# A change to a kernel

A Trainium2 kernel in raw Bass. Each change is traced through the code before it is run; then its result is given, and at the end why.

## The inputs

From the reference program:

~~~python
D_MODEL = 2048
BATCH = 1
SEQ = 512
DEPTH = 1
GLA_HEADS = 4
GLA_DK = 128
GLA_DV = 256
GLA_RANK = 16
GLA_GATE_NORM = 16.0
GLA_CHUNK = 64
SWA_HEADS = 16
SWA_KV_HEADS = 2
SWA_HEAD_DIM = 64
WINDOW = 128
ROPE_THETA = 10000.0
D_FF = 5632
CONV_WIDTH = 3
EPS = 1e-6
NEG_INF = -1e30
GLA_QK_W = GLA_HEADS * GLA_DK
GLA_V_W = GLA_HEADS * GLA_DV
SWA_Q_W = SWA_HEADS * SWA_HEAD_DIM
SWA_KV_W = SWA_KV_HEADS * SWA_HEAD_DIM
MIX_WIDTH = GLA_V_W + SWA_Q_W
IN_SPLITS = (GLA_QK_W, GLA_QK_W, GLA_V_W, GLA_V_W, GLA_RANK, SWA_Q_W, SWA_KV_W, SWA_KV_W)
IN_WIDTH = GLA_QK_W * 2 + GLA_V_W * 2 + GLA_RANK + SWA_Q_W + SWA_KV_W * 2
kernel_name = "hymba_gla_swa_sink_convffn"
_drawn_inputs = setup_inputs
def setup_inputs(seed: int = 0) -> dict:
    key = jax.random.key(seed)
    ks = jax.random.split(key, 18)
    f32 = jnp.float32
    def nrm(k, shape, scale):
        return jax.random.normal(k, shape, dtype=f32) * scale
    x = jax.random.normal(ks[0], (BATCH, SEQ, D_MODEL), dtype=f32)
    offset = jax.random.randint(ks[1], (BATCH, 1), 0, 1024, dtype=jnp.int32)
    positions = offset + jnp.arange(SEQ, dtype=jnp.int32)[None, :]
    return {
        "x": x,
        "positions": positions,
        "attn_norm": 1.0 + nrm(ks[2], (DEPTH, D_MODEL), 0.02),
        "w_in": nrm(ks[3], (DEPTH, D_MODEL, IN_WIDTH), D_MODEL ** -0.5),
        "w_a_up": nrm(ks[4], (DEPTH, GLA_RANK, GLA_QK_W), GLA_RANK ** -0.5),
        "b_a_up": nrm(ks[5], (DEPTH, GLA_QK_W), 0.1),
        "gla_norm": 1.0 + nrm(ks[6], (DEPTH, GLA_DV), 0.02),
        "sinks": nrm(ks[7], (DEPTH, SWA_HEADS), 0.5),
        "w_out": nrm(ks[8], (DEPTH, MIX_WIDTH, D_MODEL), MIX_WIDTH ** -0.5),
        "ffn_norm": 1.0 + nrm(ks[9], (DEPTH, D_MODEL), 0.02),
        "w_gate": nrm(ks[10], (DEPTH, D_MODEL, D_FF), D_MODEL ** -0.5),
        "w_up": nrm(ks[11], (DEPTH, D_MODEL, D_FF), D_MODEL ** -0.5),
        "conv_w": nrm(ks[12], (DEPTH, CONV_WIDTH, D_FF), CONV_WIDTH ** -0.5),
        "conv_b": nrm(ks[13], (DEPTH, D_FF), 0.01),
        "w_down": nrm(ks[14], (DEPTH, D_FF, D_MODEL), D_FF ** -0.5),
        "final_norm": 1.0 + nrm(ks[15], (D_MODEL,), 0.02),
    }
def setup_inputs(seed=0):
    import zlib
    import numpy as np
    out = dict(_drawn_inputs(seed))
    spreads = {}
    factors = {'attn_norm': 3.042,
     'b_a_up': 2.957,
     'gla_norm': 6.344,
     'sinks': 64.0,
     'ffn_norm': 3.981,
     'conv_b': 30.061,
     'final_norm': 7.564}
    for name, (base, spread) in spreads.items():
        noise = np.random.default_rng([zlib.crc32(name.encode()), seed]).standard_normal(out[name].shape)
        drawn = base * np.exp(spread * noise) if base else spread * noise
        out[name] = __import__('jax').numpy.asarray(drawn.astype(out[name].dtype))
    for name, factor in factors.items():
        out[name] = (out[name] * factor).astype(out[name].dtype)
    return out
~~~

## The kernel

This version passes the check below. Parts that the changes do not touch are left out, as marked.

~~~python
from contextlib import ExitStack
import numpy as np
import concourse.bass as bass
from concourse import mybir
F32 = mybir.dt.float32
F32R = mybir.dt.float32r
I32 = mybir.dt.int32
U32 = mybir.dt.uint32
ALU = mybir.AluOpType
ACT = mybir.ActivationFunctionType
AX = mybir.AxisListType
P = 128
SEQ, DM = 512, 2048
TT = SEQ // P
KT = DM // P
NW = 512
QC = 4
GH, DK, DV, RANK, CH = 4, 128, 256, 16, 64
NCH = SEQ // CH
SH, KVH, HD, WIN = 16, 2, 64, 128
THETA, EPS, NEG = 10000.0, 1e-6, -1e30
DFF = 5632
FB = DFF // NW
FT = DFF // P
C_GQ, C_GK, C_GV, C_GG = 0, 512, 1024, 2048
C_GA = 3072
C_SQ = C_GA + RANK
C_SK = C_SQ + SH * HD
SMALL = RANK + 2 * KVH * HD
Q_KQ = 4
Q_REST = Q_KQ + 8
Q_OUT = 36
Q_FFN = Q_OUT + 16
Q_LOOP = Q_FFN + 8
Q_LAST = Q_LOOP + 12 * (FB - 1)
Q_END = Q_LAST + 4
S_PREP = 64
S_GLA = 72
S_KROPE = 84
S_QROPE = (97, 113)
S_SWA = 106
UNITS = KVH * TT * 4
R_ATTN, R_FFN, R_GN, R_BA, R_ALL = 0, 16, 32, 34, 38
TWO_PI = 6.283185307179586
# ... lines 45 to 47 left out
MAGIC = 12582912.0
PI_IN = 3.1415925
Y_ACT = 768
def unit_of(u):
    return u // 16, (u % 16) // 4, 4 * (u // 16) + u % 4
def loaded(q):
    return 16 * (q // 2 + 1) + 32 * min(q // 2 + 1, 2)
def build(nc, x, positions, attn_norm, w_in, w_a_up, b_a_up, gla_norm, sinks, w_out, ffn_norm,
# ... lines 56 to 58 left out
    def place(name, shape, dt=F32, at=None):
        size = 4 * int(np.prod(shape[1:]))
        off = top[0] if at is None else at
        if at is None:
            top[0] += (size + 31) // 32 * 32
        return nc.alloc_sbuf_tensor_at(name, shape, dt, offset=off), off
# ... lines 65 to 88 left out
    rB, _ = place("rstd_bcast", [P, SEQ])
# ... lines 90 to 107 left out
    S, _ = place("S", [P, 2, DV])
# ... lines 109 to 118 left out
    posb, _ = place("posb", [P, SEQ], I32, at=o_g + 8192)
    kraw, _ = place("kraw", [P, SEQ], at=o_p)
    gsil, _ = place("gsil", [P, 4, SEQ], at=o_g + 16 * SEQ)
    conv, _ = place("conv", [P, 2, SEQ], at=o_g + 4 * SEQ)
# ... lines 123 to 126 left out
    psA = ctx.enter_context(nc.psum_tensor("psA", [P, 4, 512], F32))
    psB = ctx.enter_context(nc.psum_tensor("psB", [P, 4, 512], F32))
    ps = (psA, psB)
    def sem(name):
        return ctx.enter_context(nc.semaphore(name))
# ... lines 132 to 143 left out
    a_ready, a_turned, alow_ready = sem("a_ready"), sem("a_turned"), sem("alow_ready")
    rb_done, rb_ready = sem("rb_done"), sem("rb_ready")
    silu_scaled, conv_done = sem("silu_scaled"), sem("conv_done")
    g_scaled, hg_ready, y_act = sem("g_scaled"), sem("hg_ready"), sem("y_act")
    u_turned, u_hi, u_lo = sem("u_turned"), sem("u_hi"), sem("u_lo")
    proj_done, proj_free = sem("proj_done"), sem("proj_free")
    z_done, z_abs, z_exp, z_ln, z_min, z_la = (sem(n) for n in ("z_done", "z_abs", "z_exp", "z_ln", "z_min", "z_la"))
    bcum, e_pos, e_neg, to_last, e_last, e_dec = (sem(n) for n in ("bcum", "e_pos", "e_neg", "to_last", "e_last", "e_dec"))
# ... lines 152 to 157 left out
    den, rden, p_ready, p_turned, pT_ready, pv_done, so_ready = (
        sem(n) for n in ("den", "rden", "p_ready", "p_turned", "pT_ready", "pv_done", "so_ready"))
    gate_silu, gla_mixed = sem("gate_silu"), sem("gla_mixed")
    mix_hi, mix_lo = sem("mix_hi"), sem("mix_lo")
    bank_done, bank_free = sem("bank_done"), sem("bank_free")
    conv_in, conv_mid, silu_done, h_hi, h_lo = (sem(n) for n in ("conv_in", "conv_mid", "silu_done", "h_hi", "h_lo"))
    gain_loaded, y_ready, stored = sem("gain_loaded"), sem("y_ready"), sem("stored")
    w_in_r = w_in.rearrange("o (c p) n -> p (o c) n", p=P)
    w_out_r = w_out.rearrange("o (c p) n -> p (o c) n", p=P)
    w_gate_r = w_gate.rearrange("o (c p) n -> p (o c) n", p=P)
    w_up_r = w_up.rearrange("o (c p) n -> p (o c) n", p=P)
    w_down_r = w_down.rearrange("o (c p) n -> p (o c) n", p=P)
    x_r = x.rearrange("o (t p) d -> p (o t) d", p=P)
    out_r = out.rearrange("o (t p) d -> p (o t) d", p=P)
    groups = [(C_GV, "v"), (C_GV + NW, "v"), (C_SQ, "sq"), (C_SQ + NW, "sq"), (C_GG, "gg"), (C_GG + NW, "gg")]
    def pf_after(G):
        return 3 + 4 * G
    def quad(t, slot, width=NW):
        return t[:, slot, 0:QC * width].rearrange("p (c n) -> p c n", c=QC)
    def proj_full(eng, G, f):
        if f < 3:
            eng.wait_ge(proj_done, 2 + 3 * (G - 1) + f + 1)
        else:
            eng.wait_ge(quad_used, 4 * G + 4)
    def bank_full(eng, g, f, q_last):
        if f < 3:
            eng.wait_ge(bank_done, 3 * g + f + 1)
        else:
            eng.wait_ge(quad_used, q_last + 1)
    block = ctx.enter_context(nc.Block())
    @block.sync
    def _(sp):
        def load(q, src, slot, first=False):
            sp.lower_ap_dma(src)
            if not first:
                sp.wait_ge(lo_done, q - 1)
            sp.dma_start(quad(raw, slot), src).then_inc(raw_loaded[slot], 16)
        def load_narrow(q):
            if q >= 2:
                sp.wait_ge(lo_done, q - 1)
            dst = quad(raw, q % 2, SMALL)
            rows = w_in_r[:, QC * q:QC * q + QC, :]
            for to, col, n in ((0, C_SK, P), (P, C_GA, RANK), (P + RANK, C_SK + P, P)):
                sp.dma_start(dst[:, :, to:to + n], rows[:, :, col:col + n]).then_inc(raw_loaded[q % 2], 16)
        for n in range(4):
# ... lines 203 to 212 left out
            if n < 2:
                load_narrow(n)
        for q in range(2, Q_KQ):
            load_narrow(q)
        with sp.Fori(0, 2) as i:
            for j in range(4):
                load(Q_KQ + 4 * i + j, w_in_r[:, QC * j:QC * j + QC, bass.ds(C_GK - NW * i, NW)], j % 2)
        for n, (col, _) in enumerate(groups):
            for j in range(4):
# ... lines 222 to 245 left out
    def _(pool):
        steps = [0]
        def step(ins):
            steps[0] += 1
            ins.then_inc(pool_step, 1)
            pool.wait_ge(pool_step, steps[0])
# ... lines 252 to 272 left out
        def inverse_root(n, val, res):
            pool.wait_ge(ms_ready, n + 1)
            pool.tensor_tensor(res, val, mhalf[:, 0:1], ALU.pow).then_inc(rstd_ready, 1)
# ... lines 276 to 286 left out
        def scale_silu(b):
            for j in range(4):
                pool.wait_ge(silu_done, 4 * b + j + 1)
                pool.tensor_tensor(sg[:, j, :], sg[:, j, :], rB[:, :], ALU.mult).then_inc(silu_scaled, 1)
        pool.wait_ge(rb_ready, 2)
        scale_silu(0)
        with pool.Fori(1, FB) as b:
# ... lines 294 to 297 left out
                pool.wait_ge(sq_sum, 32 + TT * n + t + 1)
                col = slice(NW * n, NW * n + NW)
                pool.tensor_tensor(hres[:, t, col], hres[:, t, col], fgain[:, col], ALU.mult).then_inc(hg_ready, 1)
        for t in range(TT):
            inverse_root(2 * TT + t, ms[:, t:t + 1], rstd[:, t:t + 1])
    @block.scalar
    def _(act):
        def split_hi(q, slot, n=QC * NW, used=True):
            act.wait_ge(raw_loaded[slot], loaded(q) if isinstance(q, int) else 8 * (q - slot) + 80)
            if used:
                act.wait_ge(quad_used, q - 1)
            act.activation(whi[:, slot, 0:n], raw[:, slot, 0:n], ACT.Copy).then_inc(hi_done, 1)
        def square_sum(t, n, count, j):
            if not isinstance(count, int) or count >= 2:
                act.wait_ge(sq_sum, count - 1)
            act.activation(junk[:, j, :], hres[:, t, NW * n:NW * n + NW], ACT.Square,
                           accum_out=ss[:, t, n:n + 1]).then_inc(sq_sum, 1)
        def u_split_hi(r, ft):
            act.wait_ge(u_turned, KT * r + ft + 1)
            act.activation(ahi[:, (ft, (8 + ft) % KT)[r], :], psB[:, ft % 4, :], ACT.Copy,
                           scale=pc[:, (R_ATTN, R_FFN)[r] + ft:(R_ATTN, R_FFN)[r] + ft + 1]).then_inc(u_hi, 1)
        split_hi(0, 0, QC * SMALL, used=False)
        act.wait_ge(cols_ready, 2)
        for ft in range(KT):
            u_split_hi(0, ft)
            if ft % 4 == 0:
                act.wait_ge(x_loaded[ft // 4], 16)
            square_sum(ft % 4, ft // 4, ft, ft % 2)
            if ft == 3:
                split_hi(1, 1, QC * SMALL, used=False)
            if ft in (8, 12):
                split_hi(ft // 4, ft // 4 % 2, QC * SMALL)
        def gla_prep(h, k):
            if k == 0:
                act.wait_ge(z_done, h + 1)
                act.activation(t1[:, :], psB[:, 0, :], ACT.Abs, bias=pc[:, R_BA + h:R_BA + h + 1]).then_inc(z_abs, 1)
                act.wait_ge(z_abs, h + 1)
                act.activation(t1[:, :], t1[:, :], ACT.Exp, scale=-1.0).then_inc(z_exp, 1)
                act.wait_ge(z_exp, h + 1)
                act.activation(t1[:, :], t1[:, :], ACT.Ln, bias=1.0).then_inc(z_ln, 1)
            if k == 2:
                act.wait_ge(bcum, h + 1)
                act.activation(t1[:, :], bc[:, :], ACT.Exp, scale=1.0 / 16).then_inc(e_pos, 1)
                act.activation(t2[:, :], bc[:, :], ACT.Exp, scale=-1.0 / 16).then_inc(e_neg, 1)
                last = bc[:, :].rearrange("p (n c) -> p n c", c=CH)[:, :, CH - 1:CH].rearrange("p n c -> p (n c)")
                if h >= 2:
                    act.wait_ge(s_ready, 7 * (h - 1))
                act.activation(dec[:, h % 2, :], last, ACT.Exp, scale=1.0 / 16).then_inc(e_dec, 1)
            if k == 3:
                act.wait_ge(to_last, h + 1)
                act.activation(t3[:, :], t3[:, :], ACT.Exp, scale=1.0 / 16).then_inc(e_last, 1)
            if k == 4:
                act.wait_ge(kd_turned, h + 1)
                act.activation(kdT[:, h % 2, :, :], psB[:, 0, :].rearrange("p (t d) -> p t d", d=DK), ACT.Copy)\
                   .then_inc(kd_ready, 1)
        def gla_square(m):
            act.wait_ge(o_done, m + 1)
            if m >= 2:
                act.wait_ge(o_turned, m - 1)
                act.wait_ge(o_ms, m - 1)
            act.activation(on[:, m % 2, :], psB[:, 2, 0:DV], ACT.Square, accum_out=g_ss[:, m % 2:m % 2 + 1]).then_inc(o_sq, 1)
        def gla_norm_out(m):
            act.wait_ge(o_rstd, m + 1)
            act.activation(on[:, m % 2, :], psB[:, 2, 0:DV], ACT.Copy, scale=g_rs[:, m % 2:m % 2 + 1]).then_inc(o_norm, 1)
        def swa_exp(u):
            w = unit_of(u)[1] > 0
            c0 = 0 if w else WIN
            act.wait_ge(negm, u + 1)
            for e in range(2):
                act.activation(prob[:, u % 3, e, c0:], prob[:, u % 3, e, c0:], ACT.Exp,
                               bias=s_small[:, u % 3, 1, e:e + 1], scale=HD ** -0.5,
                               accum_out=s_small[:, u % 3, 3, e:e + 1]).then_inc(p_exp, 1)
            act.wait_ge(sinkm, u + 1)
            act.activation(s_small[:, u % 3, 2, :], s_small[:, u % 3, 2, :], ACT.Exp).then_inc(sink_exp, 1)
        def swa_pT(u):
            a = 0 if unit_of(u)[1] else 2
            act.wait_ge(p_turned, u + 1)
            if u >= 2:
                act.wait_ge(pv_done, u - 1)
            act.activation(pT[:, u % 2, a:, :], psB[:, 2, :].rearrange("p (a q) -> p a q", q=P)[:, a:, :], ACT.Copy)\
               .then_inc(pT_ready, 1)
        def swa_out(u):
            _, n, tile = unit_of(u)
            act.wait_ge(pv_done, u + 1)
            act.activation(sq[:, tile, P * n:P * n + P], psB[:, 3, 0:P], ACT.Copy)\
               .then_inc(so_ready, 1)
        def extras(s):
            m = s - S_GLA
            if 0 <= m < 8 * GH and m % 2 == 1:
                gla_square(m // 2)
                gla_norm_out(m // 2)
# ... lines 389 to 397 left out
        def gate_silu_part(g):
            for f in range(4 * g, 4 * g + 4):
                act.wait_ge(g_scaled, f + 1)
                act.activation(gsil[:, f % 4, :], gsil[:, f % 4, :], ACT.Silu).then_inc(gate_silu, 1)
# ... lines 402 to 410 left out
        for n, (_, kind) in enumerate(groups):
            for j in range(4):
# ... lines 413 to 415 left out
                for s in range(4 * q, 4 * q + 4):
                    if s == 4 * Q_REST + 16 * n + 15 and kind == "v":
                        for f in range(4):
                            proj_full(act, 3 + n, f)
                            act.activation(v[:, f, NW * n:NW * n + NW], psA[:, f, :], ACT.Copy, scale=rstd[:, f:f + 1])\
                               .then_inc(proj_free, 1)
                    extras(s)
        split_hi(Q_OUT, 0)
# ... lines 424 to 426 left out
        def mix_tile(m):
            kt = (8 + m) % KT
            if kt >= 8:
                act.activation(ahi[:, kt, :], sq[:, kt - 8, :], ACT.Copy).then_inc(mix_hi, 1)
            else:
                act.wait_ge(gla_mixed, kt + 1)
                act.activation(ahi[:, kt, :].rearrange("p (t c) -> p t c", t=TT), v[:, :, P * kt:P * kt + P], ACT.Copy)\
                   .then_inc(mix_hi, 1)
# ... lines 435 to 440 left out
        def h_square(n, t):
            act.wait_ge(bank_free, 4 * n + t + 1)
            act.wait_ge(sq_sum, 16 + 4 * n + t - 1)
            act.activation(junk[:, t % 2, :], hres[:, t, bass.ts(n, NW)], ACT.Square,
                           accum_out=ss[:, t, bass.ds(n, 1)]).then_inc(sq_sum, 1)
# ... lines 446 to 452 left out
        for ft in range(12):
# ... lines 454 to 457 left out
        for ft in range(12, KT):
# ... lines 459 to 463 left out
        def gate_in(b, j, g):
            act.wait_ge(bank_free, 4 * g + j + 1)
            if not isinstance(b, int) or b or j >= 2:
                act.wait_ge(silu_done, 4 * b + j - 1)
            act.activation(conv[:, j % 2, :], gate[:, j % 2, :], ACT.Identity, scale=cw[:, 2, bass.ds(4 * b + j, 1)],
                           bias=cw[:, 3, bass.ds(4 * b + j, 1)]).then_inc(conv_in, 1)
        def gate_silu_out(b, j):
            act.wait_ge(conv_done, 4 * b + j + 1)
            act.activation(sg[:, j, :], conv[:, j % 2, :], ACT.Silu).then_inc(silu_done, 1)
        def gate_evac(b, g, first=False):
            if not first:
                act.wait_ge(h_lo, 4 * b)
            gate_in(b, 0, g)
            for j in range(4):
                if j < 3:
                    gate_in(b, j + 1, g)
                gate_silu_out(b, j)
        def hidden_hi(b, g):
            for j in range(4):
                act.wait_ge(bank_free, 4 * g + j + 1)
                act.activation(hT_hi[:, j, :], sg[:, j, :], ACT.Copy).then_inc(h_hi, 1)
        split_hi(Q_FFN + 4, 0)
        split_hi(Q_FFN + 5, 1)
        gate_evac(0, 4, first=True)
        for j in range(2, 4):
            split_hi(Q_FFN + 4 + j, j % 2)
        split_hi(Q_LOOP, 0)
        with act.Fori(1, FB) as b:
            q0 = Q_LOOP - 12 + 12 * b
            g0 = 6 * b
            split_hi(q0 + 1, 1)
            hidden_hi(b - 1, g0 - 1)
            for j in range(1, 4):
                split_hi(q0 + j + 1, (j + 1) % 2)
            split_hi(q0 + 5, 1)
            gate_evac(b, g0)
            for j in range(5, 12):
                split_hi(q0 + j + 1, (j + 1) % 2)
        hidden_hi(FB - 1, 6 * FB - 1)
        for n in range(4):
            if n < 3:
                split_hi(Q_LAST + n + 1, (n + 1) % 2)
            if n >= 1:
                for t in range(TT):
# ... lines 508 to 517 left out
    def _(dve):
        setups = [0]
        def step(ins):
            setups[0] += 1
            ins.then_inc(setup_step, 1)
            dve.wait_ge(setup_step, setups[0])
        def split_lo(q, slot, n=QC * NW):
            dve.wait_ge(hi_done, q + 1)
            dve.tensor_tensor(wlo[:, slot, 0:n], raw[:, slot, 0:n], whi[:, slot, 0:n].bitcast(F32), ALU.subtract)\
               .then_inc(lo_done, 1)
        def mean_square(r, t, count, with_diag=True):
            dve.wait_ge(sq_sum, count)
            dve.tensor_reduce(ms[:, t:t + 1], ss[:, t, :], AX.X, ALU.add).then_inc(ms_step, 1)
            dve.wait_ge(ms_step, TT * r + t + 1)
            dve.tensor_scalar(ms[:, t:t + 1], ms[:, t:t + 1], 1.0 / DM, EPS, ALU.mult, ALU.add).then_inc(ms_ready, 1)
        def make_diag(r, t):
            dve.wait_ge(rstd_ready, TT * r + t + 1)
            if r:
                dve.wait_ge(rb_done, r)
            dve.tensor_scalar(diag[:, t, :], ident[:, :], rstd[:, t:t + 1], None, ALU.mult).then_inc(diag_ready, 1)
        def u_split_lo(r, ft):
            g = (R_ATTN, R_FFN)[r] + ft
            dve.wait_ge(u_hi, KT * r + ft + 1)
            to = (ft, (8 + ft) % KT)[r]
            dve.scalar_tensor_tensor(out=alo[:, to, :], in0=psB[:, ft % 4, :], scalar=pc[:, g:g + 1],
                                     in1=ahi[:, to, :].bitcast(F32), op0=ALU.mult, op1=ALU.subtract).then_inc(u_lo, 1)
        def spread_rstd(r):
            for t in range(TT):
                make_diag(r, t)
            dve.wait_ge(rb_done, r + 1)
            dve.tensor_copy(rB[:, :], psB[:, 0, :]).then_inc(rb_ready, 1)
        dve.wait_ge(rows_turned, 3)
        dve.tensor_copy(pc[:, :], psA[:, 0, 0:R_ALL]).then_inc(cols_ready, 1)
        dve.tensor_copy(cw[:, :, :], psA[:, 0, 64:64 + 4 * FT].rearrange("p (a f) -> p a f", a=4)).then_inc(cols_ready, 1)
        split_lo(0, 0, QC * SMALL)
        dve.wait_ge(cols_ready, 2)
        for ft in range(KT):
            u_split_lo(0, ft)
            if ft == 3:
                split_lo(1, 1, QC * SMALL)
            if ft in (8, 12):
                split_lo(ft // 4, ft // 4 % 2, QC * SMALL)
        split_lo(4, 0)
        for t in range(TT):
            mean_square(0, t, 12 + t + 1)
        spread_rstd(0)
        def gla_prep(h, k):
            kh, qh = kq[:, h, :], kq[:, 4 + h, :]
            if k == 0:
                dve.wait_ge(z_abs, h + 1)
                if h >= 1:
                    dve.wait_ge(e_neg, h)
                dve.tensor_scalar(t2[:, :], psB[:, 0, :], pc[:, R_BA + h:R_BA + h + 1], 0.0, ALU.add, ALU.min).then_inc(z_min, 1)
            if k == 1:
                dve.wait_ge(z_min, h + 1)
                dve.wait_ge(z_ln, h + 1)
                dve.tensor_tensor(t2[:, :], t2[:, :], t1[:, :], ALU.subtract).then_inc(z_la, 1)
                dve.wait_ge(z_la, h + 1)
                dve.tensor_tensor_scan(bc[:, :], keep[:, :], t2[:, :], 0.0, ALU.mult, ALU.add).then_inc(bcum, 1)
            if k == 2:
                dve.wait_ge(bcum, h + 1)
                if h >= 1:
                    dve.wait_ge(kd_turned, h)
                b3 = bc[:, :].rearrange("p (n c) -> p n c", c=CH)
                dve.tensor_tensor(t3[:, :].rearrange("p (n c) -> p n c", c=CH),
                                  b3[:, :, CH - 1:CH].broadcast_to([P, NCH, CH]), b3, ALU.subtract).then_inc(to_last, 1)
            if k == 3:
                dve.wait_ge(e_pos, h + 1)
                dve.scalar_tensor_tensor(out=qh, in0=qh, scalar=DK ** -0.5, in1=t1[:, :], op0=ALU.mult, op1=ALU.mult).then_inc(q_e, 1)
                dve.wait_ge(e_last, h + 1)
                dve.tensor_tensor(t3[:, :], t3[:, :], kh, ALU.mult).then_inc(k_d, 1)
                dve.wait_ge(e_neg, h + 1)
                dve.tensor_tensor(kh, kh, t2[:, :], ALU.mult).then_inc(k_e, 1)
        def gla_scores(m):
            dve.wait_ge(st_done, m + 1)
            if m >= 2:
                dve.wait_ge(gla_mm, m - 1)
            dve.copy_predicated(sT[:, m % 2, :], gla_mask[:, :].bitcast(U32), psB[:, 1, 0:P])\
               .then_inc(st_ready, 1)
        def gla_state(h, n):
# ... lines 598 to 602 left out
            if n == 0:
                if h >= 1:
                    dve.wait_ge(o_done, TT * h)
                dve.tensor_copy(new, kv).then_inc(s_ready, 1)
            else:
                dve.wait_ge(e_dec, h + 1)
                dve.wait_ge(s_ready, 7 * h + n)
                dve.scalar_tensor_tensor(out=new, in0=S[:, n % 2, :], scalar=dec[:, h % 2, n:n + 1], in1=kv,
                                         op0=ALU.mult, op1=ALU.add).then_inc(s_ready, 1)
        def gla_ms(m):
            dve.wait_ge(o_sq, m + 1)
            if m >= 2:
                dve.wait_ge(o_rstd, m - 1)
            dve.tensor_scalar(g_ms[:, m % 2:m % 2 + 1], g_ss[:, m % 2:m % 2 + 1], 1.0 / DV, EPS, ALU.mult, ALU.add).then_inc(o_ms, 1)
        def gla_out(m):
            h, c = m // TT, m % TT
            dve.wait_ge(o_turned, m + 1)
            for j in range(2):
                ins = dve.tensor_scalar(v[:, c, DV * h + P * j:DV * h + P * j + P], psB[:, 0, P * j:P * j + P],
                                        pc[:, R_GN + j:R_GN + j + 1], None, ALU.mult)
            ins.then_inc(o_ready, 1)
        rope_steps = [0]
        def rope(src, part):
            if part == 0:
                for a in range(0, P, 64):
                    dve.tensor_tensor(rtmp[a:a + 32, :], src[a + 32:a + 64, :], sinT[a + 32:a + 64, :], ALU.mult)
                    ins = dve.tensor_tensor(rtmp[a + 32:a + 64, :], src[a:a + 32, :], sinT[a:a + 32, :], ALU.mult)
                rope_steps[0] += 1
                ins.then_inc(rope_step, 1)
                dve.wait_ge(rope_step, rope_steps[0])
            else:
                rope_steps[0] += 1
                dve.tensor_tensor(src, src, cosT[:, :], ALU.mult).then_inc(rope_step, 1)
                dve.wait_ge(rope_step, rope_steps[0])
                return dve.tensor_tensor(src, src, rtmp[:, :], ALU.add)
        def swa_max(u):
            i, n, tile = unit_of(u)
            c0 = 0 if n else WIN
            k = s_small[:, u % 3, :, :]
            dve.wait_ge(sc_done, u + 1)
# ... lines 643 to 650 left out
            dve.scalar_tensor_tensor(out=k[:, 1, :], in0=k[:, 0, :], scalar=-HD ** -0.5, in1=nsink[:, hs],
                                     op0=ALU.mult, op1=ALU.min).then_inc(negm, 1)
            dve.wait_ge(negm, u + 1)
            dve.tensor_tensor(k[:, 2, :], sink_b[:, hs], k[:, 1, :], ALU.add).then_inc(sinkm, 1)
        def swa_norm(u):
            c0 = 0 if unit_of(u)[1] else WIN
            k = s_small[:, u % 3, :, :]
            dve.wait_ge(p_exp, 2 * u + 2)
            dve.wait_ge(sink_exp, u + 1)
            dve.tensor_tensor(k[:, 3, :], k[:, 3, :], k[:, 2, :], ALU.add).then_inc(den, 1)
            dve.wait_ge(den, u + 1)
            dve.reciprocal(k[:, 4, :], k[:, 3, :]).then_inc(rden, 1)
            dve.wait_ge(rden, u + 1)
            for e in range(2):
                ins = dve.tensor_scalar(prob[:, u % 3, e, c0:], prob[:, u % 3, e, c0:], k[:, 4, e:e + 1], None, ALU.mult)
            ins.then_inc(p_ready, 1)
        def extras(s):
            m = s - S_GLA
            if 0 <= m < 8 * GH:
                gla_state(m // 8, m % 8)
            if -1 <= m < 8 * GH - 1 and m % 2 == 1:
                gla_scores((m + 1) // 2)
            if 0 <= m < 8 * GH and m % 2 == 1:
                gla_ms(m // 2)
            if 0 <= m - 2 < 8 * GH and m % 2 == 1:
                gla_out((m - 2) // 2)
            if 0 <= s - S_SWA < UNITS:
# ... lines 678 to 682 left out
            if k == 0:
                dve.wait_ge(proj_free, 1)
                dve.wait_ge(trig_ready, 2)
                rope(kraw[:, :], 0)
            if k == 1:
                ins = rope(kraw[:, :], 1)
                rope_steps[0] += 1
                ins.then_inc(rope_step, 1)
                dve.wait_ge(rope_step, rope_steps[0])
                for i in range(KVH):
                    for a in range(0, P, HD):
                        ins = dve.tensor_copy(kdup[a:a + HD, i, :], kraw[HD * i:HD * i + HD, :])
                ins.then_inc(k_ready, 1)
            for g in range(2):
                k = s - S_QROPE[g]
                if 0 <= k < 8:
                    f = 4 * g + k // 2
                    if k == 0:
                        dve.wait_ge(proj_free, pf_after(4 + g + 1))
                    if k % 2 == 0:
                        if f:
                            dve.wait_ge(q_ready, f)
                        rope(sq[:, f, :], 0)
                    else:
                        rope(sq[:, f, :], 1).then_inc(q_ready, 1)
        proj_full(dve, 0, 0)
        dve.wait_ge(rb_ready, 1)
        dve.tensor_tensor(kraw[:, :], psA[:, 0, :], rB[:, :], ALU.mult).then_inc(proj_free, 1)
        for m in range(2):
            proj_full(dve, 0, (1, 3)[m])
            both = psA[:, 1 + m, 0:2 * (RANK + P)].rearrange("p (t n) -> p t n", t=2)
            r = rstd[:, 2 * m:2 * m + 2].rearrange("p (t o) -> p t o", o=1)
            dve.tensor_tensor(atok[:, 2 * m:2 * m + 2, :], both[:, :, 0:RANK], r.broadcast_to([P, 2, RANK]), ALU.mult).then_inc(a_ready, 1)
            dve.tensor_tensor(sv[:, 2 * m:2 * m + 2, :], both[:, :, RANK:], r.broadcast_to([P, 2, P]), ALU.mult).then_inc(proj_free, 1)
        split_lo(5, 1)
        dve.wait_ge(a_turned, 1)
        dve.tensor_copy(alow[:, :], psB[0:RANK, 1, :]).then_inc(alow_ready, 1)
        dve.wait_ge(small_loaded, 64)
        step(dve.tensor_scalar(ang[:, :], posb[:, :], trig_sb[:, 0:1], None, ALU.mult))
        step(dve.tensor_scalar(turns[:, :], ang[:, :], 1.0 / TWO_PI, MAGIC, ALU.mult, ALU.add))
        step(dve.tensor_scalar(turns[:, :], turns[:, :], -MAGIC, None, ALU.add))
        for part in (TP1, TP2, TP3):
            step(dve.scalar_tensor_tensor(out=ang[:, :], in0=turns[:, :], scalar=-part, in1=ang[:, :],
                                          op0=ALU.mult, op1=ALU.add))
        dve.tensor_scalar(ang[:, :], ang[:, :], PI_IN, -PI_IN, ALU.min, ALU.max).then_inc(sin_in, 1)
        dve.tensor_scalar(nsink[:, :], sink_b[:, :], -1.0, None, ALU.mult).then_inc(trig_ready, 1)
        dve.wait_ge(sin_out, 2)
        step(dve.scalar_tensor_tensor(out=cosT[:, :], in0=cosT[:, :], scalar=-2.0, in1=cosT[:, :],
                                      op0=ALU.mult, op1=ALU.mult))
        dve.tensor_scalar(cosT[:, :], cosT[:, :], 1.0, None, ALU.add).then_inc(trig_ready, 1)
        with dve.Fori(0, 2) as i:
            for j in range(1, 4):
                split_lo(Q_KQ + 1 + 4 * i + j, (j + 1) % 2)
            for f in range(4):
                proj_full(dve, i + 1, f)
                dve.tensor_tensor(kq[:, bass.ds(4 * i + f, 1), :].rearrange("p a s -> p (a s)"), psA[:, f, :], rB[:, :],
                                  ALU.mult).then_inc(proj_free, 1)
            split_lo(Q_KQ + 5 + 4 * i, 1)
        def gate_scale(g, f):
            proj_full(dve, 7 + g, f)
            if g:
                dve.wait_ge(gla_mixed, f + 1)
            else:
                dve.wait_ge(o_turned, GH * TT)
            dve.tensor_tensor(gsil[:, f, :], psA[:, f, :], rB[:, :], ALU.mult).then_inc(g_scaled, 1)
        def mix_gate(f):
            dve.wait_ge(gate_silu, f + 1)
            tile = v[:, :, P * f:P * f + P]
            dve.tensor_tensor(tile, tile, gsil[:, f % 4, :].rearrange("p (t c) -> p t c", t=TT), ALU.mult).then_inc(gla_mixed, 1)
        for n, (_, kind) in enumerate(groups):
            for j in range(4):
                q = Q_REST + 4 * n + j
                for s in range(4 * q, 4 * q + 4):
                    if 0 <= s - S_SWA - 1 < UNITS:
                        swa_norm(s - S_SWA - 1)
                    if Q_REST < q < Q_OUT - 1 and s == 4 * q:
                        split_lo(q + 1, (j + 1) % 2)
                    if s == 4 * Q_REST + 16 * n + 15:
                        for f in range(4):
                            if kind == "sq":
                                proj_full(dve, 3 + n, f)
                                dve.tensor_tensor(sq[:, 4 * (n - 2) + f, :], psA[:, f, :], rB[:, :], ALU.mult).then_inc(proj_free, 1)
                            elif n == 4:
                                gate_scale(0, f)
                    extras(s)
        split_lo(Q_OUT, 0)
        for f in range(4):
            mix_gate(f)
        def mix_tile(m):
            kt = (8 + m) % KT
            dve.wait_ge(mix_hi, m + 1)
            if kt >= 8:
                dve.tensor_tensor(alo[:, kt, :], sq[:, kt - 8, :], ahi[:, kt, :].bitcast(F32), ALU.subtract).then_inc(mix_lo, 1)
            else:
                dve.tensor_tensor(alo[:, kt, :].rearrange("p (t c) -> p t c", t=TT), v[:, :, P * kt:P * kt + P],
                                  ahi[:, kt, :].bitcast(F32).rearrange("p (t c) -> p t c", t=TT), ALU.subtract).then_inc(mix_lo, 1)
# ... lines 779 to 785 left out
        mix_tile(3)
        split_lo(Q_OUT + 1, 1)
        for m in range(4, KT):
            if m < 8:
                mix_gate(m)
            mix_tile(m)
            if m % 4 == 3:
                split_lo(Q_OUT + m // 4 + 1, (m // 4 + 1) % 2)
        def add_h(t, col, g, q_last, b):
            bank_full(dve, g, t, q_last)
            dve.tensor_tensor(hres[:, t, col], hres[:, t, col], ps[b][:, t, :], ALU.add).then_inc(bank_free, 1)
        def add_group(n):
            for t in range(TT):
                dve.wait_ge(x_back[t], 16)
                add_h(t, bass.ts(n, NW), n, Q_OUT + 4 * n + 3, 1)
        add_group(0)
        with dve.Fori(1, 3) as n:
            for j in range(4):
                split_lo(Q_OUT + 1 + 4 * n + j, (j + 1) % 2)
            add_group(n)
        for ft in range(12):
            u_split_lo(1, ft)
            if ft % 3 == 1:
                split_lo(Q_OUT + 13 + ft // 3, (1 + ft // 3) % 2)
        for t in range(TT):
            add_h(t, slice(3 * NW, DM), 3, Q_OUT + 15, 0)
        split_lo(Q_FFN + 1, 1)
        for ft in range(12, KT):
            u_split_lo(1, ft)
        for t in range(TT):
            mean_square(1, t, 16 + 12 + t + 1)
        split_lo(Q_FFN + 2, 0)
        spread_rstd(1)
        split_lo(Q_FFN + 3, 1)
        def gate_evac(b, g, q_last):
            def scale(j):
                bank_full(dve, g, j, q_last)
                if not isinstance(b, int) or j >= 2:
                    dve.wait_ge(conv_done, 4 * b + j - 1)
                dve.tensor_tensor(gate[:, j % 2, :], psA[:, j, :], rB[:, :], ALU.mult).then_inc(bank_free, 1)
            scale(0)
            for j in range(4):
                if j < 3:
                    scale(j + 1)
                tap = bass.ds(4 * b + j, 1)
                dve.wait_ge(conv_in, 4 * b + j + 1)
                dve.scalar_tensor_tensor(out=conv[:, j % 2, 1:], in0=gate[:, j % 2, 0:SEQ - 1], scalar=cw[:, 1, tap],
                                         in1=conv[:, j % 2, 1:], op0=ALU.mult, op1=ALU.add).then_inc(conv_mid, 1)
                dve.wait_ge(conv_mid, 4 * b + j + 1)
                dve.scalar_tensor_tensor(out=conv[:, j % 2, 2:], in0=gate[:, j % 2, 0:SEQ - 2], scalar=cw[:, 0, tap],
                                         in1=conv[:, j % 2, 2:], op0=ALU.mult, op1=ALU.add).then_inc(conv_done, 1)
        def up_evac(b, g, q_last):
            def low(j):
                dve.wait_ge(h_hi, 4 * b + j + 1)
                dve.tensor_tensor(hT_lo[:, j, :], sg[:, j, :], hT_hi[:, j, :].bitcast(F32), ALU.subtract).then_inc(h_lo, 1)
            for j in range(4):
                bank_full(dve, g, j, q_last)
                dve.wait_ge(silu_scaled, 4 * b + j + 1)
                dve.tensor_tensor(sg[:, j, :], sg[:, j, :], psB[:, j, :], ALU.mult).then_inc(bank_free, 1)
                if j >= 1:
                    low(j - 1)
            low(3)
        def down_evac(n, g, q_last, b):
            for t in range(TT):
                add_h(t, slice(NW * n, NW * n + NW), g, q_last, b)
        split_lo(Q_FFN + 4, 0)
        split_lo(Q_FFN + 5, 1)
        gate_evac(0, 4, Q_FFN + 3)
        for j in range(2, 4):
            split_lo(Q_FFN + 4 + j, j % 2)
        split_lo(Q_LOOP, 0)
        with dve.Fori(1, FB) as b:
            q0 = Q_LOOP - 12 + 12 * b
            g0 = 6 * b
            split_lo(q0 + 1, 1)
            up_evac(b - 1, g0 - 1, q0 - 1)
            for j in range(1, 4):
                split_lo(q0 + j + 1, (j + 1) % 2)
            split_lo(q0 + 5, 1)
            gate_evac(b, g0, q0 + 3)
            for n in range(4):
                split_lo(q0 + 6 + n, n % 2)
                down_evac(n, g0 + 1 + n, q0 + 4 + n, 1 - n % 2)
            for j in range(9, 12):
                split_lo(q0 + j + 1, (j + 1) % 2)
        up_evac(FB - 1, 6 * FB - 1, Q_LAST - 1)
        for n in range(4):
            if n < 3:
                split_lo(Q_LAST + n + 1, (n + 1) % 2)
            down_evac(n, 6 * FB + n, Q_LAST + n, n % 2)
        for t in range(TT):
# ... lines 877 to 886 left out
    def _(pe):
        def three(dst, a, b, first, last):
            pe.matmul(dst, a[0], b[0], start=first, stop=False, skip_group_check=True)
            pe.matmul(dst, a[0], b[1], start=False, stop=False, skip_group_check=True)
            return pe.matmul(dst, a[1], b[0], start=False, stop=last, skip_group_check=True)
        def weights(slot, c, a, n, width=NW):
            return tuple(quad(w, slot, width)[:, c, a:a + n] for w in (whi, wlo))
        def acts(k, a=0, n=SEQ):
            return ahi[:, k, a:a + n], alo[:, k, a:a + n]
        def feature_major(bank, slot, c, k, first, last):
            for f in range(4):
                yield f, lambda f=f: three(bank[:, f, :], weights(slot, c, P * f, P), acts(k), first, last)
        def token_major(bank, slot, c, lhs, first, last):
            for t in range(TT):
                yield t, lambda t=t: three(bank[:, t, :], lhs(t), weights(slot, c, 0, NW), first, last)
        def turn_u(r, ft):
            if ft >= 4:
                pe.wait_ge(u_lo, KT * r + ft - 3)
            if r == 0 and ft % 4 == 0:
                pe.wait_ge(x_loaded[ft // 4], 16)
            for t in range(TT):
                ins = pe.transpose(psB[:, ft % 4, P * t:P * t + P], hres[:, t, P * ft:P * ft + P], ident[:, :])
            ins.then_inc(u_turned, 1)
        def spread_rstd(r):
            pe.wait_ge(u_lo, KT * r + KT)
            pe.wait_ge(diag_ready, TT * r + TT)
            for t in range(TT):
                ins = pe.matmul(psB[:, 0, P * t:P * t + P], ones[:, :], diag[:, t, :], start=True, stop=True)
            ins.then_inc(rb_done, 1)
        pe.wait_ge(ident_ready, 2)
        pe.wait_ge(rows_loaded, 16 * 8)
        pe.transpose(psA[:, 0, 0:R_ALL], prow[0:R_ALL, 0, :], ident[0:R_ALL, 0:R_ALL]).then_inc(rows_turned, 1)
        for m in range(2):
            pe.transpose(psA[:, 0, 64 + 88 * m:64 + 88 * m + 88], prow[0:88, 1 + m, :], ident[0:88, 0:88]).then_inc(rows_turned, 1)
        for ft in range(4):
            turn_u(0, ft)
        pe.wait_ge(cols_ready, 2)
        for k in range(KT):
            q, c = k // QC, k % QC
            if c == 0:
                pe.wait_ge(lo_done, q + 1)
            pe.wait_ge(u_lo, k + 1)
            first, last = k == 0, k == KT - 1
            ins = three(psA[:, 0, :], weights(q % 2, c, 0, P, SMALL), acts(k), first, last)
            if last:
                ins.then_inc(proj_done, 1)
            for t in range(TT):
                n = (RANK + P) * (t % 2)
                ins = three(psA[:, 1 + t // 2, n:n + RANK + P], acts(k, P * t, P), weights(q % 2, c, P, RANK + P, SMALL),
                            first and t % 2 == 0, last)
                if last and t == 1:
                    ins.then_inc(proj_done, 1)
            if c == QC - 1:
                ins.then_inc(quad_used, 1)
            if k + 4 < KT:
                turn_u(0, k + 4)
        spread_rstd(0)
        pe.wait_ge(a_ready, 2)
        for t in range(TT):
            ins = pe.matmul(psB[0:RANK, 1, P * t:P * t + P], atok[:, t, :], ident[:, :], start=True, stop=True)
        ins.then_inc(a_turned, 1)
        def group(q0, bank, kind, done, free=None, extras=None, ready=None, kts=range(KT)):
            for j in range(4):
                pe.wait_ge(lo_done, q0 + j + 1)
                for c in range(QC):
                    n = QC * j + c
                    k, first, last = kts[n], n == 0, n == KT - 1
                    if ready:
                        ready(n)
                    for f in range(4):
                        if first and free:
                            free(f)
                        if kind == "token":
                            ins = three(bank[:, f, :], acts(k, P * f, P), weights(j % 2, c, 0, NW), first, last)
                        else:
                            ins = three(bank[:, f, :], weights(j % 2, c, P * f, P), acts(k), first, last)
                        if last and f < 3:
                            ins.then_inc(done, 1)
                    if c == QC - 1:
                        ins.then_inc(quad_used, 1)
                    if extras:
                        extras(4 * (q0 + j) + c)
        def turns_before(s):
            return max(0, (s - (S_GLA + 3) + 1) // 2)
        def gla_prep(h, k, s):
            if k == 0:
                if h == 0:
                    pe.wait_ge(rb_ready, 1)
                    pe.wait_ge(alow_ready, 1)
                else:
                    pe.wait_ge(kd_ready, h)
                    if turns_before(s):
                        pe.wait_ge(o_ready, turns_before(s))
                pe.matmul(psB[:, 0, :], wau[:, DK * h:DK * h + DK], alow[:, :], start=True, stop=True).then_inc(z_done, 1)
            if k == 4:
                pe.wait_ge(k_d, h + 1)
                if turns_before(s):
                    pe.wait_ge(o_ready, turns_before(s))
                for t in range(TT):
                    ins = pe.transpose(psB[:, 0, DK * t:DK * t + DK], t3[:, P * t:P * t + P], ident[:, :])
                ins.then_inc(kd_turned, 1)
        def gla_scores(m):
            h, c = m // TT, m % TT
            pe.wait_ge(k_e, h + 1)
            pe.wait_ge(q_e, h + 1)
            if m == 0:
                pe.wait_ge(masks_ready, 4)
            if m >= 1:
                pe.wait_ge(st_ready, m)
            pe.matmul(psB[:, 1, 0:P], kq[:, h, P * c:P * c + P], kq[:, 4 + h, P * c:P * c + P],
                      start=True, stop=True).then_inc(st_done, 1)
# ... lines 998 to 1021 left out
        def gla_turn(m, s):
            pe.wait_ge(o_norm, m + 1)
            pe.wait_ge(z_min, min(GH, (s - S_PREP) // 8 + 1))
            pe.wait_ge(kd_ready, min(GH, (s - S_PREP - 4) // 8 + 1))
            if m >= 1:
                pe.wait_ge(o_ready, m)
            for j in range(2):
                ins = pe.transpose(psB[:, 0, P * j:P * j + P], on[:, m % 2, P * j:P * j + P], ident[:, :])
            ins.then_inc(o_turned, 1)
        def swa_scores(u):
            i, n, tile = unit_of(u)
            a = P * (n - 1) if n else 0
            c0 = 0 if n else WIN
            pe.wait_ge(k_ready, 1)
            pe.wait_ge(q_ready, tile + 1)
# ... lines 1037 to 1046 left out
        def swa_turn(u):
            a = 0 if unit_of(u)[1] else 1
            pe.wait_ge(p_ready, u + 1)
            if u >= 1:
                pe.wait_ge(pT_ready, u)
            for kt in range(a, 2):
                for e in range(2):
                    ins = pe.transpose(psB[:, 2, P * (2 * kt + e):P * (2 * kt + e) + P], prob[:, u % 3, e, P * kt:P * kt + P],
                                       ident[:, :])
            ins.then_inc(p_turned, 1)
        def swa_pv(u):
            i, n, _ = unit_of(u)
            a = 0 if n else 1
            pe.wait_ge(pT_ready, u + 1)
            if u >= 1:
                pe.wait_ge(so_ready, u)
            for e in range(2):
                for kt in range(a, 2):
                    ins = pe.matmul(psB[HD * e:HD * e + HD, 3, 0:P],
                                    sv[:, n - 1 + kt, HD * i:HD * i + HD], pT[:, u % 2, 2 * kt + e, :],
                                    start=(kt == a), stop=(kt == 1))
            ins.then_inc(pv_done, 1)
        def extras(s):
            for h in range(GH):
                if 0 <= s - (S_PREP + 8 * h) < 8:
                    gla_prep(h, s - (S_PREP + 8 * h), s)
            m = s - S_GLA
            if 0 <= m < 8 * GH:
                gla_step(m // 8, m % 8)
            if -1 <= m < 8 * GH - 1 and m % 2 == 1:
                gla_scores((m + 1) // 2)
            if 0 <= m - 2 < 8 * GH and m % 2 == 1:
                gla_turn((m - 2) // 2, s)
            u = s - S_SWA
            if 0 <= u < UNITS:
                swa_scores(u)
            if 0 <= u - 2 < UNITS:
                swa_turn(u - 2)
            if 0 <= u - 3 < UNITS:
                swa_pv(u - 3)
        with pe.Fori(0, 2) as i:
            group(Q_KQ + 4 * i, psA, "feature", proj_done, free=lambda f: pe.wait_ge(proj_free, 4 * i + min(f + 1, 3)))
        for n, (_, kind) in enumerate(groups):
            group(Q_REST + 4 * n, psA, "token" if kind == "v" else "feature", proj_done,
                  free=(lambda f: pe.wait_ge(g_scaled, f + 1)) if n == 5 else
                       (lambda f: pe.wait_ge(proj_free, pf_after(1 + n) + f + 1)), extras=extras)
        order = [(8 + n) % KT for n in range(KT)]
        pe.wait_ge(so_ready, UNITS)
        group(Q_OUT, psB, "token", bank_done, ready=lambda k: pe.wait_ge(mix_lo, k + 1), kts=order)
        with pe.Fori(1, 3) as n:
            group(Q_OUT + 4 * n, psB, "token", bank_done, free=lambda f: pe.wait_ge(bank_free, 4 * n + f - 3), kts=order)
        def turn_h(s):
            n = s - 4 * (Q_OUT + 12)
            if n < 12:
                turn_u(1, n)
        pe.wait_ge(g_scaled, 8)
        pe.wait_ge(bank_free, 12)
        group(Q_OUT + 12, psA, "token", bank_done, kts=order, extras=turn_h)
        def down(n, q, bank, b, g, free=True):
            pe.wait_ge(lo_done, q + 1)
            for c in range(QC):
                pe.wait_ge(h_lo, 4 * b + c + 1)
                for t in range(TT):
                    if c == 0:
                        pe.wait_ge(bank_free, 4 * (g - 2) + t + 1)
                    ins = three(bank[:, t, :], (hT_hi[:, c, P * t:P * t + P], hT_lo[:, c, P * t:P * t + P]),
                                weights(n % 2, c, 0, NW), c == 0, c == QC - 1)
                    if c == QC - 1 and t < 3:
                        ins.then_inc(bank_done, 1)
            ins.then_inc(quad_used, 1)
        def freed(g):
            return lambda f: pe.wait_ge(bank_free, 4 * (g - 2) + f + 1)
        def last_h(s):
            n = s - 4 * Q_FFN
            if n == 0:
                pe.wait_ge(bank_free, 16)
            if n < 4:
                turn_u(1, 12 + n)
            if n == 9:
                spread_rstd(1)
        group(Q_FFN, psA, "feature", bank_done, free=lambda f: pe.wait_ge(bank_free, 12 + f + 1),
              ready=lambda n: pe.wait_ge(u_lo, KT + n + 1), extras=last_h, kts=order)
        pe.wait_ge(rb_ready, 2)
        group(Q_FFN + 4, psB, "feature", bank_done, kts=order)
        with pe.Fori(1, FB) as b:
            q0 = Q_LOOP - 12 + 12 * b
            g0 = 6 * b
            group(q0, psA, "feature", bank_done, free=freed(g0), kts=order)
            for n in range(4):
                down(n, q0 + 4 + n, ps[1 - n % 2], b - 1, g0 + 1 + n)
            group(q0 + 8, psB, "feature", bank_done, free=freed(g0 + 5), kts=order)
        for n in range(4):
            down(n, Q_LAST + n, ps[n % 2], FB - 1, 6 * FB + n)
    ctx.close()
_INS = ["x", "positions", "attn_norm", "w_in", "w_a_up", "b_a_up", "gla_norm", "sinks", "w_out", "ffn_norm",
        "w_gate", "w_up", "conv_w", "conv_b", "w_down", "final_norm"]
def kernel(**inputs):
# ... lines 1144 to 1146 left out
    from concourse.bass_utils import run_bass_kernel_spmd as _run
    nc = _bacc.Bacc("TRN2", target_bir_lowering=False, num_devices=1)
    arrays, args = {}, []
    for name in _INS:
        a = _np.ascontiguousarray(inputs[name])
        arrays[f"in_{name}"] = a
        args.append(nc.dram_tensor(f"in_{name}", a.shape, _mybir.dt.from_np(a.dtype), kind="ExternalInput").ap())
# ... lines 1154 to 1158 left out
    args.append(nc.dram_tensor("trig", (P, 2), _mybir.dt.float32, kind="ExternalInput").ap())
    args.append(nc.dram_tensor("out", (1, SEQ, DM), _mybir.dt.float32, kind="ExternalOutput").ap())
# ... lines 1161 to 1164 left out
~~~

## The check

Each version is built for the chip and then run in the instruction-level simulator with its race detector on. The run must end, and the outputs must be finite and agree with the reference within bounds. A version can fail by a data race, a semaphore race, a deadlock, NaN or inf, wrong values, a read of memory that it has not written, or a refusal by the build. The simulator fills memory that was never written with NaN and refuses most reads of bytes that still belong to an earlier tile. The race detector takes semaphore waits and drains, with what follows from them, as order. Queue order serves between TensorE's matmuls and transposes, except in the row-tile case below; on another engine it does not order a compute instruction's write after an earlier compute instruction's read, whatever the distance. It also counts as data races, when nothing orders them, two engines on one PSUM bank and 32-partition quadrant, reads included; two matmuls from different row tiles of one tiling mode into one bank and quadrant; and two Pool instructions in which different Q7 cores both read or both write the same 16 partitions, the cores being counted from each operand's start partition. A wait on an engine's compute instruction covers its earlier compute instructions. Most reads of SBUF or PSUM bytes last written under another tensor's name are refused, padding included.

## Change 1, to the kernel above

~~~diff
--- before.py
+++ after.py
@@ -176,7 +176,8 @@
         return t[:, slot, 0:QC * width].rearrange("p (c n) -> p c n", c=QC)
     def proj_full(eng, G, f):
         if f < 3:
-            eng.wait_ge(proj_done, 2 + 3 * (G - 1) + f + 1)
+            before = 0 if isinstance(G, int) and G == 0 else 3 * G - 1
+            eng.wait_ge(proj_done, before + f + 1)
         else:
             eng.wait_ge(quad_used, 4 * G + 4)
     def bank_full(eng, g, f, q_last):
@@ -316,10 +317,11 @@
             act.wait_ge(u_turned, KT * r + ft + 1)
             act.activation(ahi[:, (ft, (8 + ft) % KT)[r], :], psB[:, ft % 4, :], ACT.Copy,
                            scale=pc[:, (R_ATTN, R_FFN)[r] + ft:(R_ATTN, R_FFN)[r] + ft + 1]).then_inc(u_hi, 1)
-        split_hi(0, 0, QC * SMALL, used=False)
         act.wait_ge(cols_ready, 2)
         for ft in range(KT):
             u_split_hi(0, ft)
+            if ft == 0:
+                split_hi(0, 0, QC * SMALL, used=False)
             if ft % 4 == 0:
                 act.wait_ge(x_loaded[ft // 4], 16)
             square_sum(ft % 4, ft // 4, ft, ft % 2)
@@ -542,17 +544,16 @@
             dve.scalar_tensor_tensor(out=alo[:, to, :], in0=psB[:, ft % 4, :], scalar=pc[:, g:g + 1],
                                      in1=ahi[:, to, :].bitcast(F32), op0=ALU.mult, op1=ALU.subtract).then_inc(u_lo, 1)
         def spread_rstd(r):
-            for t in range(TT):
-                make_diag(r, t)
             dve.wait_ge(rb_done, r + 1)
             dve.tensor_copy(rB[:, :], psB[:, 0, :]).then_inc(rb_ready, 1)
         dve.wait_ge(rows_turned, 3)
         dve.tensor_copy(pc[:, :], psA[:, 0, 0:R_ALL]).then_inc(cols_ready, 1)
         dve.tensor_copy(cw[:, :, :], psA[:, 0, 64:64 + 4 * FT].rearrange("p (a f) -> p a f", a=4)).then_inc(cols_ready, 1)
-        split_lo(0, 0, QC * SMALL)
         dve.wait_ge(cols_ready, 2)
         for ft in range(KT):
             u_split_lo(0, ft)
+            if ft == 0:
+                split_lo(0, 0, QC * SMALL)
             if ft == 3:
                 split_lo(1, 1, QC * SMALL)
             if ft in (8, 12):
@@ -560,7 +561,8 @@
         split_lo(4, 0)
         for t in range(TT):
             mean_square(0, t, 12 + t + 1)
-        spread_rstd(0)
+        for t in range(TT):
+            make_diag(0, t)
         def gla_prep(h, k):
             kh, qh = kq[:, h, :], kq[:, 4 + h, :]
             if k == 0:
@@ -705,15 +707,16 @@
                         rope(sq[:, f, :], 0)
                     else:
                         rope(sq[:, f, :], 1).then_inc(q_ready, 1)
-        proj_full(dve, 0, 0)
-        dve.wait_ge(rb_ready, 1)
-        dve.tensor_tensor(kraw[:, :], psA[:, 0, :], rB[:, :], ALU.mult).then_inc(proj_free, 1)
         for m in range(2):
             proj_full(dve, 0, (1, 3)[m])
             both = psA[:, 1 + m, 0:2 * (RANK + P)].rearrange("p (t n) -> p t n", t=2)
             r = rstd[:, 2 * m:2 * m + 2].rearrange("p (t o) -> p t o", o=1)
             dve.tensor_tensor(atok[:, 2 * m:2 * m + 2, :], both[:, :, 0:RANK], r.broadcast_to([P, 2, RANK]), ALU.mult).then_inc(a_ready, 1)
             dve.tensor_tensor(sv[:, 2 * m:2 * m + 2, :], both[:, :, RANK:], r.broadcast_to([P, 2, P]), ALU.mult).then_inc(proj_free, 1)
+        spread_rstd(0)
+        proj_full(dve, 0, 0)
+        dve.wait_ge(rb_ready, 1)
+        dve.tensor_tensor(kraw[:, :], psA[:, 0, :], rB[:, :], ALU.mult).then_inc(proj_free, 1)
         split_lo(5, 1)
         dve.wait_ge(a_turned, 1)
         dve.tensor_copy(alow[:, :], psB[0:RANK, 1, :]).then_inc(alow_ready, 1)
@@ -815,6 +818,8 @@
         for t in range(TT):
             mean_square(1, t, 16 + 12 + t + 1)
         split_lo(Q_FFN + 2, 0)
+        for t in range(TT):
+            make_diag(1, t)
         spread_rstd(1)
         split_lo(Q_FFN + 3, 1)
         def gate_evac(b, g, q_last):
@@ -914,11 +919,13 @@
                 ins = pe.matmul(psB[:, 0, P * t:P * t + P], ones[:, :], diag[:, t, :], start=True, stop=True)
             ins.then_inc(rb_done, 1)
         pe.wait_ge(ident_ready, 2)
+        for ft in range(2):
+            turn_u(0, ft)
         pe.wait_ge(rows_loaded, 16 * 8)
         pe.transpose(psA[:, 0, 0:R_ALL], prow[0:R_ALL, 0, :], ident[0:R_ALL, 0:R_ALL]).then_inc(rows_turned, 1)
         for m in range(2):
             pe.transpose(psA[:, 0, 64 + 88 * m:64 + 88 * m + 88], prow[0:88, 1 + m, :], ident[0:88, 0:88]).then_inc(rows_turned, 1)
-        for ft in range(4):
+        for ft in range(2, 4):
             turn_u(0, ft)
         pe.wait_ge(cols_ready, 2)
         for k in range(KT):
@@ -1085,7 +1092,7 @@
             if 0 <= u - 3 < UNITS:
                 swa_pv(u - 3)
         with pe.Fori(0, 2) as i:
-            group(Q_KQ + 4 * i, psA, "feature", proj_done, free=lambda f: pe.wait_ge(proj_free, 4 * i + min(f + 1, 3)))
+            group(Q_KQ + 4 * i, psA, "feature", proj_done, free=lambda f: pe.wait_ge(proj_free, i * (f + 1) + 3))
         for n, (_, kind) in enumerate(groups):
             group(Q_REST + 4 * n, psA, "token" if kind == "v" else "feature", proj_done,
                   free=(lambda f: pe.wait_ge(g_scaled, f + 1)) if n == 5 else
~~~

### Trace

1. The diff by hunk:
 - `proj_full`: the count on `proj_done` gets its own base for G = 0.
 - ACT: `split_hi(0, ...)` moves behind `u_split_hi(0, 0)` (raw and whi slot 0, `hi_done`).
 - DVE `spread_rstd`: loses its `make_diag` loop. `split_lo(0, ...)` moves behind `u_split_lo(0, 0)`.
 - DVE: `make_diag(0, t)` now stands alone after `mean_square(0, ...)`.
 - DVE: the atok/sv loop (psA banks 1, 2) now precedes `spread_rstd(0)` (psB bank 0, rB) and the kraw product (psA bank 0), so the `proj_free` counts 1 to 3 change meaning.
 - DVE: `make_diag(1, t)` is written out before `spread_rstd(1)`.
 - PE: `turn_u(0, 0)` and `turn_u(0, 1)` precede the row transposes.
 - PE: `free` in the Q_KQ loop becomes `i * (f + 1) + 3`.

2. `proj_full`. For G = 1 the new value is 3 - 1 + f + 1 = 3 + f, and the old one 2 + 0 + f + 1 = 3 + f. For G = 9, the largest printed G with `gate_scale` at most 8, both forms are 2 + 3(G-1) + f + 1. For `i + 1` in the loop `isinstance` is false, so 3*G - 1 holds. For G = 0 the old value was f: f = 0 waited for 0 and f = 1 for 1. PE increments `proj_done` once after the last psA bank 0 group and once at `last and t == 1`, that is, when bank 1 holds t = 0 and 1. So bank 0 needs 1 and bank 1 needs 2. The new code gives 1 and 2. The old low counts were covered by the `rb_done` wait standing before them; that cover is gone for the atok/sv loop, and the new base replaces it.

3. Bank 2 in the atok/sv loop: m = 1 uses `proj_full(dve, 0, 3)`, which waits `quad_used >= 4`. Quads 0 to 3 each increment at `c == QC - 1`, on the last product of t = 3. The fourth therefore follows every write of bank 2. While DVE reads bank 1 after count 2, PE is on bank 2 (1 + t // 2 for t = 2, 3), so there is no shared bank.

4. Start of the kernel on PE. `ident_ready >= 2` is waited first, then `turn_u(0, 0)` waits `x_loaded[0]` and writes psB bank 0; `turn_u(0, 1)` writes bank 1. `u_turned` reaches 2. Then `rows_loaded` and three transposes into psA bank 0, then banks 2 and 3 of psB. Could ACT read psB bank 0 with pc unwritten? ACT still waits `cols_ready >= 2` ahead of the ft loop. DVE reads psA bank 0 after `rows_turned >= 3`, and PE waits `cols_ready >= 2` before k = 0 overwrites it. No x load is shown to depend on `rows_turned`; the sync lines holding these loads are left out.

5. The first quad's split. ACT does u_split_hi(0, 0) → `u_hi` 1, then split_hi(0) → `hi_done` 1, needing raw_loaded[0] at 48, which are three narrow DMAs. DVE does u_split_lo(0, 0) → `u_lo` 1, then waits `hi_done >= 1` → `lo_done` 1. PE at k = 0 needs `lo_done` 1 and `u_lo` 1, and both come without anything PE does after k = 0. For ft = 1 to 3 the turns have been issued before the k loop; for ft = 4, `turn_u` waits `u_lo` 1. Load q = 2 waits `lo_done` 1, so raw slot 0 is kept until both halves are made. No cycle arises, and the order of `hi_done` and `lo_done` increments stays 0, 1, 2, 3.

6. `make_diag` and the rB copy for r = 0. `make_diag(0, t)` waits `rstd_ready` t + 1, four in all, before the atok/sv loop reads `rstd[:, 2 * m:2 * m + 2]`, so those reads are ordered after Pool's writes. PE `spread_rstd(0)` waits `u_lo` 16 and `diag_ready` 4, writes psB bank 0, and gives `rb_done` 1. Then PE waits `a_ready` 2.

7. Deadlock between them? DVE's atok/sv loop needs `proj_done` 2 and `quad_used` 4 only, both before PE's `spread_rstd(0)`. DVE then waits `rb_done` 1, which PE gives after `diag_ready` 4, already incremented. PE's `a_ready` 2 comes from DVE ahead of that wait. Then `a_turned` meets DVE's wait after `split_lo(5, 1)`. The chain runs forward.
 DVE reads psB bank 0 for rB while PE may write psB[0:16, 1]: a different bank, and by the Trainium skill's PSUM page different banks do not collide. PE's next use of psB bank 0 is gla_prep h = 0, behind `rb_ready` 1 and `alow_ready` 1.

8. `proj_free`. Increments now: 1 = sv m 0 (bank 1), 2 = sv m 1 (bank 2), 3 = kraw (bank 0). atok reads the same bank just before each sv on DVE, so the sv increment covers it. In PE's loop, i = 0 waits 3 for every f, hence bank 0 is read out before overwrite. In i = 0 the four evacuations give 4, 5, 6, 7 for banks 0 to 3. For i = 1 the wait is f + 4: 4, 5, 6, 7, exact per bank. After i = 1 the total is 11, and group n = 0 waits pf_after(1) + f + 1 = 8 to 11, as before. The operand `i * (f + 1) + 3` is a loop value times an integer, like the loop's other wait expressions.

9. Other readers of the renumbered count. In the rope step for kraw, `dve.wait_ge(proj_free, 1)` now names sv m 0, not the kraw product. Is the read of kraw by `rope(kraw[:, :], 0)` unordered? The Trainium skill's VectorE page says that the engine's drain does not make a same-engine read-after-write safe, so some wait is needed. After kraw the DVE stream runs `step(dve.tensor_scalar(ang[:, :], ...))`, which increments `setup_step` and waits for it on DVE. That instruction lies after kraw, and a wait on it covers earlier ones of the engine. rope comes only at s = 84, well behind. Closed by `dve.wait_ge(setup_step, setups[0])`.
 The waits at `pf_after(5)` and above are past count 3 and keep their meaning.

10. kraw itself: `proj_full(dve, 0, 0)` waits 1, already true, and `rb_ready` 1 is waited after the rB write, so rB is read behind its own semaphore. In the kq loop rB is also behind that wait.

11. sv and atok are written earlier than before: after `quad_used` 4 or `proj_done` 2 instead of after `rb_done` 1. Only PE's spread matmuls (ones, diag) newly overlap them. The placements of atok, sv, ones and diag are left out; the printed lines show no sharing. PE reads atok behind `a_ready` 2, and sv behind later DVE increments such as `p_ready`.

12. r = 1: `make_diag(1, t)` waits `rstd_ready` 5 to 8 and `rb_done` 1, then `spread_rstd(1)` waits `rb_done` 2. The resulting instruction sequence equals the old one.

13. Left out in part: `extras`, `gla_state`, `gla_step`, `kernel`, `swa_max`, `swa_scores`. An unseen wait on `proj_free` below 4 would be the remaining exposure; none is printed beyond those of steps 8 and 9. The riskiest new access is PE's write of psA bank 0 in the first Q_KQ group against DVE's late read for kraw, closed by the wait of `3` at i = 0. Next comes the earlier read of bank 1, closed by count 2. With nothing left open, the forecast is a pass.

Verdict before the run: it passes the check (chance of passing: 91 in 100).

### Result

The version passed the check.

## Why change 1 passed

A near version failed with a data race:

~~~text
PsumBankConflict: PSUM bank conflict (core 0): DVE READ(psA) and the earlier PE WRITE(psA) both use PSUM bank 1, partitions 0-31, and nothing orders them: the earlier instruction is PE instruction #301 and engine DVE is only synchronized with PE instructions through #295.
Prior Instruction I-3927 :  PE Matmult out=[dt.float32@psA_set+656:[[2048, 128], [1, 144]]] in=[dt.float32r@whi_50_set+2992:[[4096, 128], [1, 144]], dt.float32r@actT_lo_53_set+7808:[[8192, 128], [1, 128]]] start_tensor_calc=False stop_tensor_calc=True tile_size=(128, 128) tile_position=(0, 0)  update:S[proj_done]++1
[cut]
~~~

From that version to this one:

~~~diff
--- before.py
+++ after.py
@@ -177,5 +177,6 @@
     def proj_full(eng, G, f):
         if f < 3:
-            eng.wait_ge(proj_done, 2 + 3 * (G - 1) + f + 1)
+            before = 0 if isinstance(G, int) and G == 0 else 3 * G - 1
+            eng.wait_ge(proj_done, before + f + 1)
         else:
             eng.wait_ge(quad_used, 4 * G + 4)
~~~

The place most easily broken is the read of psA bank 1 in the atok/sv loop, which the change moves ahead of the `rb_done` wait. PE increments `proj_done` for G = 0 twice: after the last product into bank 0, then at `if last and t == 1`, when bank 1 is complete. Bank 1 therefore needs count 2. The new `before = 0` gives 0 + 1 + 1 = 2 for f = 1.

In the near version the formula gives 2 + 3·(0 - 1) + 1 + 1 = 1, so DVE passes once bank 0 is finished. The message shows this: DVE reads psA bank 1, is synchronized with PE only through #295, and PE #301, a write that itself carries `S[proj_done]++1`, is unordered. Only the base count differs between the two versions.

In the kernel before the change the same low count stood, but `dve.wait_ge(rb_done, ...)` in `spread_rstd(0)` came earlier on DVE, and PE gives `rb_done` after all these products. Bank 2 waits `quad_used` 4, after its last product.

The rule, in the message and the Trainium skill's PSUM page, is that two engines need ordering on one bank and quadrant; on the chip such an overlap raises a collision error, and the early read could also take incomplete sums (not run).

The trace in hindsight. The forecast was right. Step 2 decided it: it recounted `proj_done`, found the old value 1 for f = 1 covered only by the `rb_done` wait, and saw the new base replace that cover.

One false number, in step 2: "the largest printed G with `gate_scale` at most 8", set beside "G = 9"; the calls reach `7 + g`, with g = 0 printed and g = 1 implied by PE's `pe.wait_ge(g_scaled, 8)`, so 8. The formulas agree for any G above 0, so nothing hung on it. Step 11 is also wrong that only PE's spread matmuls newly overlap the atok and sv writes: the first pass of the loop starts at `proj_done` 2, so PE's last products for t = 2 and 3 into bank 2 can overlap it too, as step 3 had said. Those products read `ahi`, `alo`, `whi` and `wlo`, and the pass shows no conflict there.

Steps 4, 11 and 13 leaned on left-out lines: the x loads, the placements of atok, sv, ones and diag, and unseen `proj_free` waits. The pass settles these for the simulator.

To carry over. When a consumer is moved ahead of a wait, recount every remaining semaphore threshold it relies on, the first-group case of a shared count formula included, since the moved wait may have hidden a threshold that is too low.
